# A change to a kernel

A Trainium2 kernel in raw Bass. Each change is traced through the code before it is run; then its result is given, and at the end why.

## The inputs

From the reference program:

~~~python
D_MODEL = 1024
BATCH = 1
SEQ = 512
DEPTH = 2
DEC_BATCH = 8
DEC_SEQ = 8
PAST_LEN = 256
PAGE_SIZE = 128
N_A = DEPTH // 2
N_B = DEPTH - N_A
CONV_W = 31
N_HEADS = 16
N_KV = 4
GROUP = N_HEADS // N_KV
HEAD_DIM = D_MODEL // N_HEADS
KV_W = N_KV * HEAD_DIM
Q_W = N_HEADS * HEAD_DIM
L_CMP = 32
STRIDE = 16
CMP_R = L_CMP // STRIDE
CMP_HID = 2 * HEAD_DIM
L_SEL = 64
TOP_N = 16
WINDOW = 512
Q_BLK = 128
D_FF = (8 * D_MODEL + 3 * 256 - 1) // (3 * 256) * 256
N_MOD = 6 * DEPTH + 4
EPS = 1e-6
FORCE = 1e3
NEG = -1e30
kernel_name = 'yoco_conformer_nsa_decoder_step'
~~~

The reference program's inputs, by name, type and shape:

~~~text
x_prompt: float32 [1, 512, 1024]
x_sample: float32 [8, 8, 1024]
cache_kv: float32 [20, 128, 4, 4, 64]
page_table: int32 [8, 2]
state_win: float32 [8, 256, 2, 4, 64]
state_conv: float32 [1, 8, 30, 1024]
c_prompt: float32 [1, 1024]
c_sample: float32 [8, 1024]
w_ada: float32 [1024, 16384]
b_ada: float32 [16384]
norm_g: float32 [2, 2, 1024]
conv_w_pw1: float32 [1, 1024, 2048]
conv_b_pw1: float32 [1, 2048]
conv_w_dw: float32 [1, 31, 1024]
conv_b_dw: float32 [1, 1024]
conv_ln_g: float32 [1, 1024]
conv_ln_b: float32 [1, 1024]
conv_w_pw2: float32 [1, 1024, 1024]
ffn_w_up: float32 [2, 1024, 5632]
ffn_w_down: float32 [2, 2816, 1024]
kv_norm_g: float32 [1024]
w_kv: float32 [1024, 1536]
w_cmp1: float32 [2, 32, 64, 128]
w_cmp2: float32 [2, 128, 64]
pe_cmp: float32 [2, 32, 64]
nsa_w_in: float32 [1, 1024, 1072]
nsa_w_o: float32 [1, 1024, 1024]
final_norm_g: float32 [1024]
~~~

## The kernel

This version passes the check below. Parts that the changes do not touch are left out, as marked.

~~~python
from contextlib import ExitStack
import concourse.bass as bass
from concourse import mybir
F32 = mybir.dt.float32
F32R = mybir.dt.float32r
I32 = mybir.dt.int32
ACT = mybir.ActivationFunctionType
ALU = mybir.AluOpType
AX = mybir.AxisListType
P = 128
D = 1024
DC = D // P
# ... lines 13 to 15 left out
T = TP + TS
# ... lines 17 to 32 left out
SLOPES = [2.0 ** (-8.0 * (h + 1) / NH) for h in range(NH)]
R_NG, R_B1, R_BDW, R_LNG, R_LNB, R_KVG, R_FING, R_PE, R_END = 0, 32, 48, 56, 64, 72, 80, 88, 120
NORMS = [(R_NG, 0, 1), (R_NG + 8, 3, 4), (R_KVG, 12, 13), (R_NG + 16, 6, 7), (R_NG + 24, 9, 10), (R_FING, 14, 15)]
GATES = [2, 5, 5, 8, 11, 11]
HALF_NORM = [1, 2, 4, 5]
HALF_RES = [0, 2, 3, 5]
UNITS = []
for _j in range(DC):
    UNITS += [("pw1", 0, DC, _j * P, P), ("pw1", 0, DC, D + _j * P, P)]
U_PW2 = len(UNITS)
UNITS += [("pw2", 0, DC, _m * P, P) for _m in range(DC)]
CONV_AT = {2 * j + 4: j for j in range(DC - 2)}
ROWS_AT = {2 * j + 2: j for j in range(DC - 1)}
def _ffn_units(layer):
    out = []
    for hf in range(2):
        for p in range(FHC):
            out += [(f"up{layer}", 0, DC, hf * FH + p * P, P), (f"up{layer}", 0, DC, FF + hf * FH + p * P, P)]
        out += [(f"down{layer}", hf * FH, FHC, m * P, P) for m in range(DC)]
    return out
U_FFN = [len(UNITS), 0]
UNITS += _ffn_units(0)
U_KV = len(UNITS)
UNITS += [("kv", 0, DC, _m * P, P) for _m in range(12)]
U_IN = len(UNITS)
UNITS += [("in", 0, DC, _m * P, P) for _m in range(DC)] + [("in", 0, DC, D, 3 * NH)]
U_WO = len(UNITS)
UNITS += [("wo", 0, DC, _m * P, P) for _m in range(DC)]
U_FFN[1] = len(UNITS)
UNITS += _ffn_units(1)
NU = len(UNITS)
F_UNITS = 2 * FHC + DC
STEPS = (CW + 3) // 4
RING = 3
LOOP_PAIRS = 3
LOOPS = FHC // LOOP_PAIRS
assert 2 * LOOP_PAIRS % RING == 0
STRIP = 512
N_STRIP = 16 * D // STRIP
STRIPS_FIRST = 4
ROW_BUF = [0, 1, 2, 3, 4, 5, 6]
ROW_BANK = [0, 1, 2, 0, 1, 2, 2]
# ... lines 75 to 83 stand in the diff
SMP_FRONT = [2, 6, 7, 9, 10, 11, 12, 13]
SMP_BACK = [3, 8, 8, 10, 12, 12, 14, 15]
def KVI(n):
    return PROMPTS[n]
def _blocks(n):
    i = KVI(n)[1]
    return [(2, 0)] + [(br, kb) for br in range(2) for kb in range(i + 1)]
def _back(n):
    steps = len(_blocks(n))
    out = []
    for x_ in range(0, steps, 2):
        out += [("turn", n, y) for y in range(x_, min(x_ + 2, steps))]
        if x_:
            out += [("prod", n, x_ - 2), ("prod", n, x_ - 1)]
    return out + [("prod", n, steps - 1)]
def _attention_plan():
    plan, items = [], []
    def put(m):
        plan.append(m)
        if m[0] == "s_prod" or m[0] == "prod" and m[2] == len(_blocks(m[1])) - 1:
            items.append(("sample" if m[0] == "s_prod" else "prompt", m[1]))
            plan.append(("out", len(items) - 1, 0))
    for j in range(len(PROMPTS) + 1):
        more = j < len(PROMPTS)
        new = [("score", j, a) for a in range(4)] + [("cmp", j, 0)] if more else []
        old = _back(j - 1) if j else [("s_gates", 0, 0), ("p_gates", 0, 0)] + [("vc", h, 0) for h in range(4)]
        seq = new[:1]
        for k in range(1, len(new)):
            seq += old[:1] + new[k:k + 1]
            old = old[1:]
        smp = []
        for b in range(NB):
            if SMP_BACK[b] == j:
                smp += [("s_turn", b, 0), ("s_turn", b, 1), ("s_prod", b, 0), ("s_oturn", b, 0)]
        for b in range(NB):
            if SMP_FRONT[b] == j:
                smp += [("s_keys", b, 0), ("s_keys", b, 1), ("s_score", b, 0), ("s_weigh", b, 0)]
        rest, n_old, n_smp = [], 0, 0
        while n_old < len(old) or n_smp < len(smp):
            if n_smp < len(smp) and (n_smp * max(len(old), 1) < n_old * len(smp) or n_old == len(old)):
                rest.append(smp[n_smp])
                n_smp += 1
# ... lines 126 to 139 left out
assert TURN[("s_gates", 0, 0)] % 2 == 0 and TURN[("p_gates", 0, 0)] % 2 == 1
# ... lines 141 to 146 left out
assert min(WO_AT) > SPLIT_WO
KV_SLOT = {4: 0, 5: 1, 8: 2, 9: 3, 0: 4, 1: 5, 2: 6, 3: 7, 6: 8, 7: 9, 10: 10, 11: 11}
def build(nc, a, o, c):
    ctx = ExitStack()
    with ctx:
# ... lines 152 to 172 left out
        Hh = at("Hh", [P, DC, T], rH, F32R)
        Hl = at("Hl", [P, DC, T], rH + DC * T * 4, F32R)
# ... lines 175 to 183 left out
        assert DC * (CW - 1 + TP) + DC * NB * (CW - 1 + NT) + DC * T <= 2 * FHC * T
        us4 = at("us4", [P, 4, (CW - 1 + NT) * NB], rF + (DC * (CW - 1 + TP) + DC * NB * (CW - 1 + NT) + DC * T) * 4)
        assert (DC * (CW - 1 + TP) + DC * NB * (CW - 1 + NT) + DC * T + 4 * NB * (CW - 1 + NT)) <= 2 * FHC * T
# ... lines 187 to 198 left out
        assert off + 2496 + 1920 <= rF + 2 * FHC * T * 4
        rR = region(RING * FHC * P * 4)
        raw = at("raw", [P, RING, FHC, P], rR)
        PTs = at("PTs", [P, 7, P], rR)
        Ps = at("Ps", [P, 2, 2, NKS], rR + FHC * P * 4)
        rW = region(2 * RING * FHC * P * 4)
        wh = at("wh", [P, RING, FHC, P], rW, F32R)
        wl = at("wl", [P, RING, FHC, P], rW + RING * FHC * P * 4, F32R)
        tabs = at("tabs", [P, NB, NKS], rW)
        KT = at("KT", [P, 2, 2, 2, P], rW + 26624)
        assert NB * NKS * 4 <= 10240 and 26624 + 4096 <= 2 * RING * FHC * P * 4
        mods = place("mods", [P, 16 * DC, 1 + NB])
        rA = region(RING_ADA * 4 * STRIP * 4)
        ada = at("ada", [P, RING_ADA, 4, STRIP], rA)
# ... lines 213 to 227 left out
        assert o3 + 1312 <= rA + RING_ADA * 4 * STRIP * 4
# ... lines 229 to 280 left out
        assert base[0] <= nc.sbuf_usable_end, (base[0], nc.sbuf_usable_end)
        ps = ctx.enter_context(nc.psum_tensor("ps", [P, 8, 512], F32))
        def tile(u, w=P):
            s = 2 * (u % RING)
# ... lines 285 to 291 left out
        def end_unit(g):
            return [U_PW2, U_FFN[0] + F_UNITS + 2 * FHC, U_WO, U_FFN[1] + F_UNITS + 2 * FHC][g] + DC - 2
        def row_of(s_):
            return ada_rows[s_ >= STRIPS_FIRST + 2][:, s_ % 4, :]
# ... lines 296 to 302 left out
        raw_in = [S(f"raw_in{i}") for i in range(RING)]
# ... lines 304 to 306 left out
        ada_used, ada_row, ada_tr, ada_ev = S("ada_used"), S("ada_row"), S("ada_tr"), S("ada_ev")
# ... lines 308 to 313 left out
        def load_unit(sp, u, shift=0):
            name, r0, K, c0, w = UNITS[u]
            slot = u % RING
            src = W[name][r0:r0 + K * P, :].rearrange("(c p) n -> p c n", p=P)
            sp.dma_start(raw[:, slot, 0:K, 0:w], src[:, :, bass.ds(c0 + shift, w)]).then_inc(raw_in[slot], 16)
        def load_ada(sp, n):
            if n >= RING_ADA:
                sp.wait_ge(ada_used, n - RING_ADA + 1)
            c0, k0 = ORDER[n // 2] * STRIP, n % 2 * 4
            sp.dma_start(ada[:, n % RING_ADA], wada[:, k0:k0 + 4, c0:c0 + STRIP]).then_inc(ada_in[n % RING_ADA], 16)
# ... lines 324 to 337 left out
                   8: [("hidden", 1)]}
        CMP_END = {2: [("bias", 0)], 3: [("turn", 1)], 4: [("turn", 3)], 5: [("keys", 0)], 6: [("turn", 5)],
                   7: [("turn", 7)], 8: [("keys", 1)], 9: [("pairs", 0)], 11: [("prompt", 0)]}
        RT_PLAN = {0: [], 1: [0], 2: [1, 2], 3: [3, 4], 4: [5, 6], 5: [7, 8], 6: [9, 10, 11], 7: [12, 13, 14]}
        def turned(eng, m):
            j = TURN[m]
            eng.wait_ge(S("pt_act") if j % 2 else S("pt_dve"), j // 2 + 1)
        def smp_done(eng):
            for par in range(2):
                mine = [b for b in range(NB) if TURN[("s_oturn", b, 0)] % 2 == par]
                if mine:
                    turned(eng, ("s_oturn", mine[-1], 0))
        block = ctx.enter_context(nc.Block())
        @block.sync
        def _(sp):
            sp.dma_start(ident[:], c["ident"]).then_inc(S("id_in"), 16)
            n_ada = 0
            def strips(n):
                nonlocal n_ada
                while n_ada < min(n, 2 * N_STRIP):
                    load_ada(sp, n_ada)
                    n_ada += 1
            u_next = 0
            def unit():
                nonlocal u_next
                if u_next >= RING:
                    sp.wait_ge(lo_ready, u_next - RING + 1)
                load_unit(sp, u_next)
                u_next += 1
            strips(4)
            unit()
            unit()
            strips(8)
            unit()
            strips(9)
            unit()
            strips(11)
            unit()
            strips(12)
            unit()
            strips(2 * (STRIPS_FIRST + STRIPS_AHEAD) + RING_ADA)
            for u in range(2, U_PW2):
# ... lines 380 to 386 stand in the diff
                while u_next < to:
# ... lines 388 to 397 stand in the diff
                    for b in range(NB):
                        if b < 2:
                            sp.wait_ge(tile_done, U_WO)
                        elif b == 2:
                            sp.wait_ge(S("gs_dve"), 2)
                            sp.wait_ge(S("pt_pe"), TURN[("p_gates", 0, 0)] + 1)
                        else:
                            sp.wait_ge(S("s_pv"), b - 2)
                        for pg in range(NPG):
                            page = sp.value_load(pgt[0:1, b * NPG + pg:b * NPG + pg + 1], min_val=0,
                                                 max_val=a["cache_kv"].shape[0] - 1)
                            n = PG // 2
                            sp.dma_start(Cs[b % 3][pg * n:(pg + 1) * n],
                                         page_rows[bass.ds(page, 1), :, :, 512:1024].rearrange("n q e f -> (n q) e f"))\
                                .then_inc(S(f"s_in{b % 3}"), 16)
                        sp.dma_start(Cw[b % 3][:], win_rows[b]).then_inc(S(f"s_in{b % 3}"), 16)
                    sp.wait_ge(S("s_pv"), NB)
                    plain(U_WO + RING)
                for hf in range(2):
                    u0 = U_FFN[layer] + hf * F_UNITS
                    plain(u0)
                    n = 2 * LOOP_PAIRS
                    with sp.Fori(0, LOOPS) as i:
                        for k in range(n):
                            sp.wait_ge(lo_ready, i * n + (u0 + k - RING + 1))
                            load_unit(sp, u0 + k, shift=i * (LOOP_PAIRS * P))
                    u_next = u0 + LOOPS * n
                    plain(u0 + F_UNITS)
            plain(NU)
        @block.gpsimd
        def _(pool):
            def load_rows(bk):
                if bk < 4:
                    src = a["x_prompt"][0, bk * P:(bk + 1) * P, :]
                elif bk == 4:
                    src = a["x_sample"].rearrange("b t d -> (b t) d")
                else:
                    src = a["state_conv"].rearrange("l b t d -> (l b t) d")[120 * (bk - 5):120 * (bk - 4), :]
                pool.dma_start(rows_in(bk), src).then_inc(S(f"xi_in{ROW_BUF[bk]}"), 16)
            for bk in range(5):
                load_rows(bk)
            wd = a["conv_w_dw"].rearrange("a w (c p) -> (a w c) p", p=P)
# ... lines 440 to 457 left out
            pool.wait_ge(ada_used, 2 * STRIPS_FIRST - 1)
            for bk in range(5, 7):
                load_rows(bk)
            pool.wait_ge(tile_done, U_PW2)
# ... lines 462 to 466 left out
            pool.wait_ge(tile_done, U_PW2 + 1)
            pool.wait_ge(ada_ev, 16 * DC)
# ... lines 469 to 550 left out
        def _(act):
            A = nc.scalar.activation
            def split_hi(u, ub=None):
# ... lines 554 to 556 left out
                if ub is None:
                    act.wait_ge(raw_in[u % RING], 16 * (u // RING + 1))
                    if u >= RING:
                        act.wait_ge(tile_done, u - RING + 1)
                else:
                    i, n = ub
                    act.wait_ge(raw_in[u % RING], i * (16 * n // RING) + 16 * (u // RING + 1))
                    act.wait_ge(tile_done, i * n + (u - RING + 1))
                A(wh[:, u % RING, 0:K, 0:w], raw[:, u % RING, 0:K, 0:w], ACT.Copy).then_inc(hi_ready, 1)
            def strip_out(s_, turned):
                if s_ is not None:
                    act.wait_ge(ada_used, 2 * s_ + 2)
                    if s_ >= 4:
                        act.wait_ge(ada_tr, s_ - 3)
                    A(row_of(s_), strip_bank(s_), ACT.Copy).then_inc(ada_row, 1)
                if turned is not None:
                    act.wait_ge(ada_tr, turned + 1)
                    for k in range(4):
                        q = 4 * ORDER[turned] + k
                        A(mods[:, q, :], ps[:, 7, 32 * k:32 * k + 9], ACT.Identity, bias=badaT[:, q:q + 1]).then_inc(ada_ev, 1)
# ... lines 577 to 595 left out
            def hi_half(g, h, cc):
# ... lines 597 to 599 left out
                dst = Hh if k < 5 else xf
                A(dst[:, cc, h * HT:h * HT + n], t2[:, cc % 2, h * HT:h * HT + n], ACT.Identity,
                  bias=mods[:, NORMS[k][1] * DC + cc, 0:1]).then_inc(S("n_hi"), 1)
            def end_stage(g):
# ... lines 604 to 625 left out
                else:
                    act.wait_ge(S("n_s"), 3 * g + 3)
                    A(Hh[:, :, TP:T], fs[:], ACT.Copy).then_inc(S("n_hi"), 1)
                for cc in range(DC):
                    hi_half(g, 1, cc)
            def norm3_hi():
# ... lines 632 to 634 left out
                A(Hh[:, :, TP:T], fs[:], ACT.Copy).then_inc(S("n3_hi"), 1)
                for cc in range(DC):
# ... lines 637 to 639 left out
                    A(Hh[:, cc, 0:TP], t2[:, cc % 2, 0:TP], ACT.Identity,
# ... lines 641 to 676 left out
            strip_out(0, None)
            square0(4, DC)
            strip_out(1, None)
            split_hi(0)
            act.wait_ge(S("vec_dve"), 3)
            strip_out(None, 0)
            split_hi(1)
            root0()
            strip_out(None, 1)
            strip_out(2, None)
            strip_out(None, 2)
            def norm0_smp(q):
                act.wait_ge(S("n0_s"), 3 * q + 3)
                A(Hh[:, 4 * q:4 * q + 4, TP:T], fs[:, 4 * q:4 * q + 4], ACT.Copy).then_inc(S("n0_hi"), 1)
            def norm0_hi(cc):
                act.wait_ge(S("n0_t"), cc + 1)
                A(Hh[:, cc, 0:TP], t2[:, cc % 2, 0:TP], ACT.Identity, bias=mods[:, cc, 0:1]).then_inc(S("n0_hi"), 1)
# ... lines 694 to 697 left out
            strip_out(3, None)
            norm0_hi(3)
            strip_out(None, 3)
# ... lines 701 to 717 left out
                          ACT.Copy).then_inc(S("us4_in"), 1)
            def sample_out(j):
                act.wait_ge(S("cs_pe"), j + 1)
                A(y[:, j, TP:T].rearrange("p (b t) -> p t b", b=NB), ps[:, conv_bank(j), 2 * P:2 * P + TS].rearrange("p (t b) -> p t b", b=NB),
                  ACT.Identity, bias=vT[:, R_BDW + j:R_BDW + j + 1]).then_inc(S("cs_ev"), 1)
            s_ = STRIPS_FIRST
            for j in range(DC):
                for k in range(2):
                    u = 2 * j + k
                    if STRIP_PLAN[u] > 1:
                        strip_out(s_, s_ - 1)
                        s_ += 1
                    if k == 1:
                        act.wait_ge(tile_done, u + 1)
                        if j >= 2:
                            act.wait_ge(tile_free, 2 * (j - 1))
                        else:
                            act.wait_ge(S("n0_lo"), 10)
                        A(halves(t2[:, j % 2, :]), tile(u), ACT.Sigmoid,
                          bias=vT[:, R_B1 + DC + j:R_B1 + DC + j + 1]).then_inc(S("sig"), 1)
                    if u == 1:
                        split_hi(3)
                        strip_out(s_, None)
                        for h in range(2):
                            block_out(6, h)
                        s_ += 1
                    if u:
                        split_hi(u + SPLIT_AHEAD)
                    if u in CONV_AT:
                        sample_out(CONV_AT[u])
                    if STRIP_PLAN[u]:
                        strip_out(s_, s_ - 1)
                        s_ += 1
                    if u in ROWS_AT:
                        sample_rows(ROWS_AT[u])
            act.wait_ge(S("up4_pad"), 1)
            act.wait_ge(tile_free, U_PW2)
            for g in range(4):
                for sh in range(4):
                    n = min(TP + 4 * STEPS - 4, CW - 1 + TP - sh)
                    A(up4[32 * sh:32 * sh + 32, g, 0:n], u_p[32 * g:32 * g + 32, DC - 1, sh:sh + n], ACT.Copy).then_inc(S("up4_in"), 1)
                if g == 1:
# ... lines 760 to 765 stand in the diff
            sample_out(DC - 1)
            act.wait_ge(S("cr_pe"), 1)
            A(stage[0:CW - 1, 0, :].rearrange("p (b f) -> p b f", b=2), ps[0:CW - 1, 0:2, :], ACT.Copy).then_inc(S("cr_ev"), 1)
            A(stage[0:TS, 1, :].rearrange("p (b f) -> p b f", b=2), ps[0:TS, 2:4, :], ACT.Copy).then_inc(S("cr_ev"), 1)
            def ln_squares(h, c0, c1):
                for cc in range(c0, c1):
                    act.wait_ge(S("ln_yc"), DC * h + cc + 1)
                    A(half(sqb[:, cc], h), half(y[:, cc], h), ACT.Square).then_inc(S("ln_sq"), 1)
            def ln_root(h):
                act.wait_ge(S("ln_ss"), h + 1)
                A(half(r, h), ps[:, 4 + h, 0:HT], ACT.Sqrt, scale=1.0 / D, bias=epst[:]).then_inc(S("ln_rms"), 1)
            def ln_hi(h):
                for cc in range(DC):
                    act.wait_ge(S("ln_t"), DC * h + cc + 1)
                    A(half(y[:, cc], h), half(t2[:, cc % 2], h), ACT.Silu, scale=vT[:, R_LNG + cc:R_LNG + cc + 1],
                      bias=vT[:, R_LNB + cc:R_LNB + cc + 1]).then_inc(S("ln_s"), 1)
                    act.wait_ge(S("ln_s"), DC * h + cc + 1)
                    A(half(Hh[:, cc], h), half(y[:, cc], h), ACT.Copy).then_inc(S("ln_hi"), 1)
            A(scrap[:], epst[:], ACT.Sqrt).then_inc(S("ln_tb"), 1)
            act.wait_ge(S("ln_pe"), DC)
            for h in range(2):
                A(half(mu, h), ps[:, 4 + h, 0:HT], ACT.Copy, scale=1.0 / D).then_inc(S("ln_mu"), 1)
            ln_squares(0, 0, DC)
# ... lines 789 to 809 stand in the diff
                    u0 = U_FFN[layer] + hf * F_UNITS
                    q0 = (2 * layer + hf) * FHC
                    for p in range(FHC):
                        ua, q = u0 + 2 * p, q0 + p
                        t = t2[:, q % 2, :]
                        act.wait_ge(tile_done, ua + 1)
                        split_hi(ua + SPLIT_AHEAD)
                        if q >= 2:
                            act.wait_ge(S("ff_lo"), q - 1)
                        A(halves(t), tile(ua), ACT.Silu).then_inc(S("ff_silu"), 1)
# ... lines 820 to 825 stand in the diff
                            square(1 + 2 * layer, m)
            end_stage(0)
            ffn(0)
            end_stage(1)
            def cmp_turn(b):
                act.wait_ge(S("ct_pe"), b + 1)
                if b == 4:
                    act.wait_ge(S("hs_pe"), 2)
                A(CPv[:, :, b % 4].rearrange("p f h n -> p h n f"),
                  ps[:, 7, :].rearrange("p (h n f) -> p h n f", h=NKV, f=8), ACT.Copy).then_inc(S("cp_act"), 1)
            def cmp_hidden(g2):
                n = 4 * NKV * NCS
                for t in range(2):
                    act.wait_ge(S("hs_pe"), 2 * g2 + t + 1)
                    if t == 0 and g2 == 1:
                        act.wait_ge(S("kc_pe"), 1)
                    dst = t2[:, 1, 0:n] if t == 0 else hv_s[:, g2 * n:(g2 + 1) * n]
                    A(dst, ps[:, 6 + t, 0:n], ACT.Silu, bias=peb[:, t:t + 1]).then_inc(S("hc"), 1)
            def cmp_bias():
                act.wait_ge(S("hp_pe"), 1)
                A(peb[:], ps[:, 6, 0:2], ACT.Copy).then_inc(S("hc"), 1)
                act.wait_ge(S("hc"), 1)
            def cmp_prompt(t):
                act.wait_ge(S("hp_pe"), 2 + t)
                A(hps[:, t, 0:G * NCP], ps[:, 6 + t, 0:G * NCP], ACT.Silu, bias=peb[:, t:t + 1]).then_inc(S("hc"), 1)
            def compress(steps):
                for what, arg in steps:
                    if what == "bias":
                        cmp_bias()
                    elif what == "turn":
                        cmp_turn(arg)
                    elif what == "hidden":
                        cmp_hidden(arg)
            for f in range(12):
                if f == 3:
                    act.wait_ge(S("n_lo"), 34)
                compress(CMP_MID.get(f, []))
                split_hi(U_KV + f + SPLIT_AHEAD)
                compress(CMP_END.get(f, []))
            def rows_out(k):
                tb, g3 = k // 3, k % 3
                n = P if tb < 4 else TS
# ... lines 868 to 971 left out
        def _(dve):
            V = nc.vector
            def split_lo(u):
# ... lines 975 to 978 left out
                V.tensor_tensor(wl[:, u % RING, 0:K, 0:w], raw[:, u % RING, 0:K, 0:w],
                                wh[:, u % RING, 0:K, 0:w].bitcast(F32), ALU.subtract).then_inc(lo_ready, 1)
            def per_seq(ap):
                return ap.unsqueeze(3).to_broadcast([P, DC, NB, NT])
            def coefficients(k, n):
                g0, sh, sc = NORMS[k]
                dve.wait_ge(ada_ev, 2 * max(4 * (sh + 1), 4 * (sc + 1)))
# ... lines 986 to 1020 left out
            def end_stage(g):
# ... lines 1022 to 1032 left out
                def low(h, cc):
                    n = HT if h == 0 else TP - HT
                    if k < 5:
                        dve.wait_ge(S("n_hi"), 17 * g + 9 * h + cc + 1)
                        V.scalar_tensor_tensor(Hl[:, cc, h * HT:h * HT + n], t2[:, cc % 2, h * HT:h * HT + n],
                                               mods[:, sh * DC + cc, 0:1], Hh[:, cc, h * HT:h * HT + n].bitcast(F32),
# ... lines 1039 to 1076 left out
                if k < 5:
                    dve.wait_ge(S("n_hi"), 17 * g + 9)
                    V.tensor_tensor(Hl[:, :, TP:T], fs[:], Hh[:, :, TP:T].bitcast(F32), ALU.subtract).then_inc(S("n_lo"), 1)
# ... lines 1080 to 1083 left out
            def norm3():
# ... lines 1085 to 1101 left out
                V.tensor_tensor(Hl[:, :, TP:T], fs[:], Hh[:, :, TP:T].bitcast(F32), ALU.subtract).then_inc(S("n3_lo"), 1)
                for cc in range(DC):
                    dve.wait_ge(S("n3_hi"), cc + 2)
                    V.scalar_tensor_tensor(Hl[:, cc, 0:TP], t2[:, cc % 2, 0:TP], mods[:, sh * DC + cc, 0:1],
                                           Hh[:, cc, 0:TP].bitcast(F32), ALU.add, ALU.subtract).then_inc(S("n3_lo"), 1)
# ... lines 1107 to 1157 left out
            def norm0(q):
                c4 = slice(4 * q, 4 * q + 4)
                dve.wait_ge(ada_ev, 8 * (q + 1))
# ... lines 1161 to 1178 left out
                def low(cc):
                    dve.wait_ge(S("n0_hi"), cc + q + 2)
                    V.scalar_tensor_tensor(Hl[:, cc, 0:TP], t2[:, cc % 2, 0:TP], mods[:, cc, 0:1],
                                           Hh[:, cc, 0:TP].bitcast(F32), ALU.add, ALU.subtract).then_inc(S("n0_lo"), 1)
# ... lines 1183 to 1185 left out
                V.tensor_tensor(Hl[:, c4, TP:T], fs[:, c4, :], Hh[:, c4, TP:T].bitcast(F32), ALU.subtract).then_inc(S("n0_lo"), 1)
# ... lines 1187 to 1251 left out
            dve.wait_ge(tile_free, U_PW2)
# ... lines 1253 to 1261 left out
                dve.wait_ge(S("ln_mu"), h + 1)
                for cc in range(DC):
                    V.tensor_tensor(half(y[:, cc], h), half(y[:, cc], h), half(mu, h), ALU.subtract).then_inc(S("ln_yc"), 1)
            def ln_t(h, cc):
                if cc >= 2:
                    dve.wait_ge(S("ln_s"), DC * h + cc - 1)
                V.tensor_tensor(half(t2[:, cc % 2], h), half(y[:, cc], h), half(r, h), ALU.mult).then_inc(S("ln_t"), 1)
            for h in range(2):
                dve.wait_ge(S("ln_rms"), h + 1)
                V.reciprocal(half(r, h), half(r, h)).then_inc(S("ln_r"), 1)
                dve.wait_ge(S("ln_r"), h + 1)
                dve.wait_ge(S("ln_yc"), 2 * DC)
                ln_t(h, 0)
                ln_t(h, 1)
                for cc in range(DC):
                    if cc + 2 < DC:
                        ln_t(h, cc + 2)
                    dve.wait_ge(S("ln_hi"), DC * h + cc + 1)
                    V.tensor_tensor(half(Hl[:, cc], h), half(y[:, cc], h), half(Hh[:, cc], h).bitcast(F32), ALU.subtract).then_inc(S("ln_lo"), 1)
            dve.wait_ge(ada_ev, 8 * 3)
            for m in range(DC - 2):
                residual(0, m, U_PW2 + m)
                split_lo(U_PW2 + m + SPLIT_AHEAD)
                add_square(0, m)
            def ffn(layer):
                for hf in range(2):
                    u0 = U_FFN[layer] + hf * F_UNITS
                    q0 = (2 * layer + hf) * FHC
                    for p in range(FHC):
                        q = q0 + p
                        split_lo(u0 + 2 * p + SPLIT_AHEAD)
                        dve.wait_ge(tile_done, u0 + 2 * p + 2)
                        dve.wait_ge(S("ff_silu"), q + 1)
                        t = halves(t2[:, q % 2, :])
                        V.tensor_tensor(t, tile(u0 + 2 * p + 1), t, ALU.mult).then_inc(tile_free, 2)
                        split_lo(u0 + 2 * p + 1 + SPLIT_AHEAD)
                        dve.wait_ge(S("ff_hi"), q + 1)
                        V.tensor_tensor(al[:, p, :], t2[:, q % 2, :], ah[:, p, :].bitcast(F32), ALU.subtract).then_inc(S("ff_lo"), 1)
                    dve.wait_ge(x_upd, DC * (1 + 3 * layer + hf))
                    for m in range(DC - 2 if hf else DC):
                        u = u0 + 2 * FHC + m
                        residual(1 + 3 * layer + hf, m, u)
# ... lines 1304 to 1310 stand in the diff
            dve.wait_ge(S("n_lo"), 34)
            def cmp_turn(b):
                dve.wait_ge(S("ct_pe"), b + 1)
                if b == 4:
                    dve.wait_ge(S("hs_pe"), 1)
                V.tensor_copy(CPk[:, :, b % 4].rearrange("p f h n -> p h n f"),
                              ps[:, 6, :].rearrange("p (h n f) -> p h n f", h=NKV, f=8)).then_inc(S("cp_dve"), 1)
            def cmp_keys(g2):
                dve.wait_ge(S("kc_pe"), g2 + 1)
                src = ps[0:64, 6, 0:4 * NKV * NCS].rearrange("p (b h n) -> p h b n", b=4, h=NKV)
                for par in range(2):
                    V.tensor_copy(kcT_s[64 * par:64 * par + 64, :, 4 * g2:4 * g2 + 4, :], src[:, par::2]).then_inc(S("kc_dve"), 1)
            def cmp_pairs():
                dve.wait_ge(S("cr_out"), 16 * (1 + NT))
                for th in range(2 * NKV):
                    for par in range(2):
                        src = kvT[64 * (th % 2):64 * (th % 2) + 64, KV_SLOT[th // 2], par:TP:2]
                        V.tensor_copy(P2[64 * par:64 * par + 64, :, th].rearrange("p f n -> p n f"),
                                      src.rearrange("p (n f) -> p n f", f=8)).then_inc(S("p2"), 1)
            def cmp_prompt_out():
                dve.wait_ge(S("kc_pe"), 3)
                for par in range(2):
                    V.tensor_copy(kcT_p[64 * par:64 * par + 64, :, :],
                                  ps[0:64, 6, 0:G * NCP].rearrange("p (h n) -> p h n", n=NCP)).then_inc(S("kc_dve"), 1)
                dve.wait_ge(S("kc_pe"), 4)
                V.tensor_copy(vc_p[0:NCP].rearrange("p h d -> p (h d)"), ps[0:NCP, 7, 0:NKV * HD]).then_inc(S("kc_dve"), 1)
            def compress(steps):
                for what, arg in steps:
                    if what == "turn":
                        cmp_turn(arg)
                    elif what == "keys":
                        cmp_keys(arg)
                    elif what == "pairs":
                        cmp_pairs()
            for f in range(12):
                u = U_KV + f
                compress(CMP_MID.get(f, []))
                dve.wait_ge(tile_done, u + 1)
                V.tensor_copy(halves(kvT[:, KV_SLOT[f], :]), tile(u)).then_inc(tile_free, 1)
                split_lo(u + SPLIT_AHEAD)
                if f == 9:
                    dve.wait_ge(tile_free, u + 1)
# ... lines 1353 to 1398 left out
            def weights(n):
# ... lines 1400 to 1411 left out
                if i == 0:
                    V.tensor_tensor(z, z, maskc[:].unsqueeze(1).to_broadcast([P, G, NCP]), ALU.mult).then_inc(S("zmask"), 1)
                    dve.wait_ge(S("zmask"), sum(KVI(k)[1] == 0 for k in range(n + 1)))
# ... lines 1415 to 1526 left out
        def _(pe):
# ... lines 1528 to 1530 left out
            def dense(u, hi, lo, ready=None, tiles=1, midway=None, ahead=None):
                K, w = UNITS[u][2], UNITS[u][4]
                pe.wait_ge(lo_ready, u + tiles)
                if u + tiles > RING:
                    pe.wait_ge(tile_free, u + tiles - RING)
                for k in range(K):
                    if ahead:
                        ahead(k)
                    if ready:
                        ready(k)
                    if midway and k == K // 2:
                        midway()
                    for v in range(u, u + tiles):
                        s = v % RING
                        for i, (wt, rt) in enumerate(((wh, hi), (wh, lo), (wl, hi))):
# ... lines 1546 to 1550 left out
            def strip_half(s_, hf):
                n = 2 * s_ + hf
                pe.wait_ge(ada_in[n % RING_ADA], 16 * (n // RING_ADA + 1))
                if hf == 0 and s_ >= 2:
                    pe.wait_ge(ada_row, s_ - (s_ == 2))
                if hf == 0 and s_ == 1:
                    pe.wait_ge(S("xi_dve"), 5)
                    pe.wait_ge(S("xi_act"), 5)
                for k in range(4):
                    for g in range(4):
                        last = M(strip_bank(s_)[32 * g:32 * g + 32], cpad[:, 4 * hf + k, :], ada[:, n % RING_ADA, k, g * P:g * P + P],
                                 start=(hf == 0 and k == 0), stop=(hf == 1 and k == 3))
                last.then_inc(ada_used, 1)
            def strip(s_):
                strip_half(s_, 0)
                strip_half(s_, 1)
            convs = 0
            def turn_strip(s_):
                pe.wait_ge(ada_row, s_ + 1)
                if convs:
                    pe.wait_ge(S("cs_ev"), convs)
                if s_:
                    pe.wait_ge(ada_ev, 4 * s_)
                tr(ps[:, 7, 0:P], row_of(s_)).then_inc(ada_tr, 1)
# ... lines 1575 to 1583 left out
            def block_of(u, k, h, hi, lo, K):
                s = u % RING
                for i, (wt, rt) in enumerate(((wh, hi), (wh, lo), (wl, hi))):
# ... lines 1587 to 1589 left out
            def last_pair(g, hi, lo):
                u0 = end_unit(g)
                K = UNITS[u0][2]
                for h in range(2):
                    for u in (u0, u0 + 1):
                        if h == 0:
                            pe.wait_ge(lo_ready, u + 1)
                            pe.wait_ge(tile_free, u + 1 - RING)
                        for k in range(K):
                            if h == 1 and u == u0 and k == 4:
                                stat_half(g, 0)
                            last = block_of(u, k, h, hi, lo, K)
                        last.then_inc(S("tile_half") if h == 0 else tile_done, 1)
            def first_three(g):
                u0 = end_unit(g) + 2
                pe.wait_ge(lo_ready, u0 + 2)
                pe.wait_ge(tile_free, u0 + 2 - RING)
                for k in range(DC):
# ... lines 1608 to 1610 left out
                    for u in (u0, u0 + 1):
                        block_of(u, k, 0, Hh, Hl, DC)
                pe.wait_ge(lo_ready, u0 + 3)
                pe.wait_ge(tile_free, u0 + 3 - RING)
                for k in range(DC):
                    block_of(u0 + 2, k, 0, Hh, Hl, DC)
                for k in range(DC):
                    pe.wait_ge(S("n_lo"), 17 * g + 9 + k + 1)
                    for u in (u0, u0 + 1):
                        last = block_of(u, k, 1, Hh, Hl, DC)
                        if k == DC - 1:
                            last.then_inc(tile_done, 1)
                for k in range(DC):
                    last = block_of(u0 + 2, k, 1, Hh, Hl, DC)
# ... lines 1625 to 1663 left out
            turn_strip(0)
            pe.wait_ge(S("st_a0"), 6)
            sum_chunk(sqb[:, 4, :], 4, S("st_c0"), DC - 3, bank=4)
            turn_strip(1)
            strip_half(2, 0)
            strip_half(2, 1)
            turn_strip(2)
# ... lines 1671 to 1676 left out
            def first_strips(k):
                if k == 1:
                    strip_half(3, 1)
                    turn_strip(3)
# ... lines 1681 to 1684 left out
            s_ = STRIPS_FIRST + STRIPS_AHEAD
            def next_strip():
                nonlocal s_
                strip(s_)
                turn_strip(s_ - 1)
                s_ += 1
            def sample_conv(j):
                pe.wait_ge(S("taps_in") if j < 2 else S("taps_dve"), j + 1 if j < 2 else j - 1)
                pe.wait_ge(S("us4_in") if j < DC - 1 else S("us4_dve"), 16 * (j + 1) if j < DC - 1 else 16)
                for i in range(STEPS):
                    for g in range(4):
                        last = M(ps[32 * g:32 * g + 32, conv_bank(j), 2 * P:2 * P + TS], taps4[:, j % 2, g, i, :],
                                 us4[:, g, 4 * i * NB:(4 * i + NT) * NB], start=(i == 0), stop=(i == STEPS - 1))
                last.then_inc(S("cs_pe"), 1)
            dense(0, Hh, Hl, normed0, tiles=2, ahead=first_strips)
            strip_half(4, 1)
            block_in(6)
            pe.wait_ge(S("xi_act"), 9)
            for u in range(2, U_PW2):
                dense(u, Hh, Hl, midway=next_strip if STRIP_PLAN[u] > 1 else None)
                if u in CONV_AT:
                    pe.wait_ge(ada_ev, 4 * (s_ - 1))
                    sample_conv(CONV_AT[u])
                    convs += 1
                if STRIP_PLAN[u]:
                    next_strip()
            pe.wait_ge(ada_ev, 4 * (s_ - 1))
            sample_conv(DC - 2)
            convs += 1
            next_strip()
            pe.wait_ge(tile_free, U_PW2)
            for cc in range(DC):
                tr(ps[0:CW - 1, cc // 4, (cc % 4) * P:(cc % 4 + 1) * P], u_p[:, cc, TP:TP + CW - 1])
            for cc in range(DC):
                last = tr(ps[0:TS, 2 + cc // 4, (cc % 4) * P:(cc % 4 + 1) * P],
                          u_s[:, cc, CW - 1:, :].rearrange("p t b -> p (t b)"))
            last.then_inc(S("cr_pe"), 1)
            def sum_y(cc):
                pe.wait_ge(S("cs_ev"), cc + 1)
                pe.wait_ge(S("conv"), (CW + 1) * (cc + 1))
                sum_chunk(y[:, cc, :], cc, S("ln_pe"), bank=4)
            for cc in range(DC - 2):
                sum_y(cc)
            pe.wait_ge(S("taps_dve"), DC - 2)
            pe.wait_ge(S("up4_in"), 16)
            pe.wait_ge(S("cs_ev"), DC - 1)
            pe.wait_ge(ada_ev, 4 * (s_ - 1))
            for i in range(STEPS):
                for g in range(4):
# ... lines 1734 to 1740 stand in the diff
            pe.wait_ge(S("cs_ev"), DC)
            pe.wait_ge(S("pc_ev"), 1)
            sum_chunk(y[:, DC - 1, :], DC - 1, S("ln_pe"), bank=4)
            for h in range(2):
                pe.wait_ge(S("ln_mu"), 2)
                for cc in range(DC):
# ... lines 1747 to 1753 stand in the diff
                pe.wait_ge(lo_ready, u0 + 2)
                for h in range(2):
                    for k in range(DC):
                        pe.wait_ge(S("ln_lo"), DC * h + k + 1)
                        for u in (u0, u0 + 1):
                            last = block_of(u, k, h, Hh, Hl, DC)
                            if h == 1 and k == DC - 1:
                                last.then_inc(tile_done, 1)
# ... lines 1762 to 1771 stand in the diff
                    dense(u0, hi, lo, ready, tiles=tiles)
# ... lines 1773 to 1785 stand in the diff
                    q0 = (2 * layer + hf) * FHC
                    if hf == 0:
# ... lines 1788 to 1793 stand in the diff
            ffn(0)
            w1s = (w1k, w1v)
            def cmp_bias():
                pe.wait_ge(S("w1_in"), 32)
                pe.wait_ge(S("st_rms"), 5)
                for t in range(2):
                    for j in range(LC // 2):
                        last = M(ps[:, 6, t:t + 1], w1s[t][:, j, :], vT[:, R_PE + 16 * t + j:R_PE + 16 * t + j + 1],
                                 start=(j == 0), stop=(j == LC // 2 - 1))
                last.then_inc(S("hp_pe"), 1)
                pe.wait_ge(S("hc"), 1)
            def cmp_turn(b):
                pe.wait_ge(S(f"cc_in{b % 2}"), 64 * (b // 2 + 1))
                if b:
                    pe.wait_ge(S("cp_dve"), b)
                    pe.wait_ge(S("cp_act"), b)
                if b == 4:
                    pe.wait_ge(S("kc_dve"), 2)
                    pe.wait_ge(S("hc"), 3)
                for t in range(2):
                    for h in range(NKV):
                        last = tr(ps[:, 6 + t, h * P:(h + 1) * P], Cb[b % 2][:, NKV * t + h].rearrange("p e d -> p (e d)"))
                last.then_inc(S("ct_pe"), 1)
            def cmp_hidden(g2):
                pe.wait_ge(S("cp_dve"), 4 * g2 + 4)
                pe.wait_ge(S("cp_act"), 4 * g2 + 4)
                n = 4 * NKV * NCS
                for t, cp in enumerate((CPk, CPv)):
                    for j in range(LC // 2):
                        last = M(ps[:, 6 + t, 0:n], w1s[t][:, j, :],
                                 cp[:, j % 8].rearrange("p b h n -> p (b h) n")[:, :, j // 8:j // 8 + NCS],
                                 start=(j == 0), stop=(j == LC // 2 - 1))
                    last.then_inc(S("hs_pe"), 1)
            def cmp_keys(g2):
                n = 4 * NKV * NCS
                pe.wait_ge(S("hc"), 2 + 2 * g2)
                M(ps[0:HD, 6, 0:n], w2t[:, 0, :], t2[:, 1, 0:n], start=True, stop=True).then_inc(S("kc_pe"), 1)
            def cmp_prompt():
                pe.wait_ge(S("p2"), 16)
                pe.wait_ge(S("kc_dve"), 4)
                pe.wait_ge(S("hc"), 5)
                for t in range(2):
# ... lines 1836 to 1861 left out
            for f in range(12):
                if f >= RING:
                    dense(U_KV + f, Hh, Hl, midway=lambda: compress(CMP_MID.get(f, [])))
# ... lines 1865 to 1873 left out
            dense(U_IN, Hh, Hl, normed3, tiles=RING, midway=cmp_prompt_out)
            pe.wait_ge(S("kc_dve"), 7)
            for t in range(DC + 1):
                if t >= RING:
                    dense(U_IN + t, Hh, Hl)
# ... lines 1879 to 2053 left out
            updated(U_WO, Oh, Ol, 2, None, RING)
# ... lines 2055 to 2126 left out
~~~

## The check

Each version is built for the chip and then run in the instruction-level simulator with its race detector on. The run must end, and the outputs must be finite and agree with the reference within bounds. A version can fail by a data race, a semaphore race, a deadlock, NaN or inf, wrong values, a read of memory that it has not written, or a refusal by the build. The simulator fills memory that was never written with NaN and refuses most reads of bytes that still belong to an earlier tile.

## Change 1, to the kernel above

~~~diff
--- before.py
+++ after.py
@@ -75,9 +75,10 @@
 ORDER = [0, 2, 1, 3] + list(range(4, N_STRIP))
 STRIPS_AHEAD = 1
 STRIP_PLAN = [0, 0, 2, 2] + [1, 2] * 5 + [1, 1]
-STRIPS_TAIL, STRIPS_LN, STRIPS_PW2 = 1, 2, 3
+STRIPS_TAIL = 1
+STRIPS_FFN, FFN_PAIR = 5, 2
 assert len(STRIP_PLAN) == U_PW2
-assert STRIPS_FIRST + STRIPS_AHEAD + sum(STRIP_PLAN) + STRIPS_TAIL + STRIPS_LN + STRIPS_PW2 == N_STRIP
+assert STRIPS_FIRST + STRIPS_AHEAD + sum(STRIP_PLAN) + STRIPS_TAIL + STRIPS_FFN == N_STRIP
 RING_ADA = 3
 PROMPTS = [(0, 1), (0, 3), (1, 3), (1, 1), (2, 1), (0, 2), (2, 3), (0, 0),
            (3, 3), (1, 0), (1, 2), (2, 0), (2, 2), (3, 1), (3, 2), (3, 0)]
@@ -380,7 +381,7 @@
                 if u < U_PW2 - 1:
                     unit()
                 strips(n_ada + 2 * STRIP_PLAN[u])
-            strips(2 * (N_STRIP - STRIPS_PW2) + RING_ADA)
+            strips(2 * (N_STRIP - STRIPS_FFN))
             assert u_next == U_PW2 + RING
             def plain(to):
                 nonlocal u_next
@@ -388,10 +389,6 @@
                     sp.wait_ge(lo_ready, u_next - RING + 1)
                     load_unit(sp, u_next)
                     u_next += 1
-            for m in range(STRIPS_PW2):
-                plain(U_PW2 + RING + 1 + m)
-                strips(n_ada + 2)
-            assert n_ada == 2 * N_STRIP
             for layer in range(2):
                 if layer:
                     plain(U_WO)
@@ -760,6 +757,9 @@
                     sample_out(DC - 2)
             strip_out(s_, s_ - 1)
             s_ += STRIPS_TAIL
+            strip_out(None, s_ - 1)
+            for n in range(2 * s_, 2 * s_ + RING_ADA):
+                load_ada(act, n)
             act.wait_ge(S("pc_pe"), 1)
             A(y[:, DC - 1, 0:TP], ps[:, 7, 0:TP], ACT.Identity,
               bias=vT[:, R_BDW + DC - 1:R_BDW + DC]).then_inc(S("pc_ev"), 1)
@@ -789,21 +789,12 @@
             ln_squares(1, 0, 4)
             ln_root(0)
             ln_squares(1, 4, DC)
-            strip_out(s_, s_ - 1)
-            s_ += 1
             ln_root(1)
             ln_hi(0)
-            strip_out(s_, s_ - 1)
-            s_ += 1
             ln_hi(1)
             for m in range(DC - 2):
                 split_hi(U_PW2 + m + SPLIT_AHEAD)
                 square(0, m)
-                if m < STRIPS_PW2:
-                    strip_out(s_, s_ - 1)
-                    s_ += 1
-                elif m == STRIPS_PW2:
-                    strip_out(None, N_STRIP - 1)
             def ffn(layer):
                 act.wait_ge(S("n_lo"), 17 * (1 if layer == 0 else 3))
                 for hf in range(2):
@@ -820,6 +811,11 @@
                         split_hi(ua + 1 + SPLIT_AHEAD)
                         act.wait_ge(tile_free, ua + 2)
                         A(ah[:, p, :], t, ACT.Copy).then_inc(S("ff_hi"), 1)
+                        if layer == 0 and hf == 0 and 0 <= p - FFN_PAIR <= STRIPS_FFN:
+                            n = N_STRIP - STRIPS_FFN + p - FFN_PAIR
+                            strip_out(n if n < N_STRIP else None, n - 1 if p > FFN_PAIR else None)
+                            for k in range(2 * n + RING_ADA, min(2 * n + RING_ADA + 2, 2 * N_STRIP)):
+                                load_ada(act, k)
                     for m in range(DC - 2 if hf else DC):
                         split_hi(u0 + 2 * FHC + m + SPLIT_AHEAD)
                         if hf:
@@ -1304,7 +1300,7 @@
                         split_lo(u + SPLIT_AHEAD)
                         if hf:
                             add_square(1 + 2 * layer, m)
-            dve.wait_ge(ada_ev, 4 * N_STRIP)
+            dve.wait_ge(ada_ev, 4 * (N_STRIP - STRIPS_FFN))
             end_stage(0)
             ffn(0)
             end_stage(1)
@@ -1734,7 +1730,8 @@
                     last = M(ps[32 * g:32 * g + 32, 7, 0:TP], taps4[:, (DC - 1) % 2, g, i, :], up4[:, g, 4 * i:4 * i + TP],
                              start=(i == 0), stop=(i == STEPS - 1))
             last.then_inc(S("pc_pe"), 1)
-            pe.wait_ge(ada_row, s_)
+            turn_strip(s_ - 1)
+            pe.wait_ge(ada_ev, 4 * s_)
             sample_conv(DC - 1)
             convs += 1
             sum_y(DC - 2)
@@ -1747,7 +1744,6 @@
                     pe.wait_ge(S("ln_sq"), DC * h + cc + 1)
                     last = M(ps[:, 4 + h, 0:HT], ones[:], half(sqb[:, cc], h), start=(cc == 0), stop=(cc == DC - 1))
                 last.then_inc(S("ln_ss"), 1)
-            next_strip()
             pe.wait_ge(S("cr_ev"), 2)
             def first_pw2():
                 u0 = U_PW2
@@ -1762,10 +1758,8 @@
                     pe.wait_ge(lo_ready, u0 + 3)
                     for k in range(DC):
                         last = block_of(u0 + 2, k, h, Hh, Hl, DC)
-                    if h == 0:
-                        next_strip()
                 last.then_inc(tile_done, 1)
-            def updated(u0, hi, lo, g, ready, tiles, strips=0, begin=None):
+            def updated(u0, hi, lo, g, ready, tiles, begin=None):
                 if begin:
                     begin()
                 else:
@@ -1773,13 +1767,9 @@
                 for m in range(DC if g is None else DC - 2):
                     if m >= tiles:
                         dense(u0 + m, hi, lo)
-                    if tiles - 1 <= m < tiles - 1 + strips:
-                        next_strip()
-                    elif strips and m == tiles - 1 + strips:
-                        turn_strip(N_STRIP - 1)
                 if g is not None:
                     last_pair(g, hi, lo)
-            updated(U_PW2, Hh, Hl, 0, None, RING, STRIPS_PW2, first_pw2)
+            updated(U_PW2, Hh, Hl, 0, None, RING, first_pw2)
             def ffn(layer):
                 for hf in range(2):
                     u0 = U_FFN[layer] + hf * F_UNITS
@@ -1788,6 +1778,12 @@
                         first_three(2 * layer)
                     for p in range(RING * (hf == 0), 2 * FHC):
                         dense(u0 + p, Hh, Hl)
+                        if layer == 0 and hf == 0 and p % 2 and 0 <= p // 2 - FFN_PAIR <= STRIPS_FFN:
+                            n = N_STRIP - STRIPS_FFN + p // 2 - FFN_PAIR
+                            if n < N_STRIP:
+                                strip(n)
+                            if p // 2 > FFN_PAIR:
+                                turn_strip(n - 1)
                     def ready(cc):
                         pe.wait_ge(S("ff_lo"), q0 + cc + 1)
                     updated(u0 + 2 * FHC, ah, al, 1 + 2 * layer if hf else None, ready, 1)
~~~

### Trace

1. The diff, hunk by hunk.
- Constants: STRIPS_LN and STRIPS_PW2 go; STRIPS_FFN = 5 and FFN_PAIR = 2 come; the sum assert changes.
- sync: the target of the last `strips(...)` changes, and the three pw2 load rounds are removed.
- scalar, tail: `strip_out(None, s_ - 1)` plus RING_ADA loads of `ada` on the act queue (`ada_in`, `ada_used`).
- scalar, LN and pw2: the strip_outs are removed.
- scalar, ffn: strip_out and further act loads for pairs 2 to 7.
- vector: `ada_ev` threshold before end_stage(0) drops.
- tensor, tail: `turn_strip(s_ - 1)` and an `ada_ev` wait replace the `ada_row` wait (PSUM bank 7).
- tensor, LN, pw2 and `updated`: next_strip calls are removed.
- tensor, ffn: strips and turns after odd units.

2. Constants. N_STRIP = 16 * 1024 / 512 = 32. STRIP_PLAN sums to 4 + 15 + 2 = 21. 4 + 1 + 21 + 1 + 5 = 32, so the assert holds; its length is 4 + 10 + 2 = 16 = U_PW2. This closes.

3. Strip index. On scalar, s_ starts at 4, gains 1 at u == 1 and 21 over the plan, giving 26; `strip_out(26, 25)`, then s_ = 27. On PE, s_ starts at 5, gains 21, giving 26; `next_strip()` after sample_conv(DC - 2) does strip(26) and turn_strip(25), leaving 27. The two agree.

4. Sync loads. The ramp ends at `strips(2 * (STRIPS_FIRST + STRIPS_AHEAD) + RING_ADA)`: n_ada = 13, loads 0 to 12. The loop runs `strips(n_ada + 2 * STRIP_PLAN[u])` for u = 2 to 15. First trips: u = 2 gives 17, u = 3 gives 21. A middle trip, u = 8 (plan 1), moves 33 to 35. By u = 14 n_ada is 53, and u = 15 gives 55. The total is 13 + 42 = 55, loads 0 to 54. Then `strips(2 * (N_STRIP - STRIPS_FFN))` asks for 54. The helper is `while n_ada < min(n, 2 * N_STRIP)`, and 55 < 54 is false, so it does nothing. Sync has issued load 54.

5. Scalar loads. `for n in range(2 * s_, 2 * s_ + RING_ADA): load_ada(act, n)` with s_ = 27 gives n = 54, 55, 56. Is load 54 issued twice? Yes: by sync at u = 15 and by scalar in the tail. Both write `ada[:, 54 % 3]`, slot 0, and both add 16 to ada_in[0].

6. Does anything order the two? Sync's copy waits `ada_used >= 52`. Scalar's also waits 52 inside load_ada; before it, strip_out(26, ..) waits ada_used 54 and strip_out(None, 26) waits ada_tr 27. Those come from PE, whose strip halves have waited on ada_in only through load 53. For slot 0 the last such wait is load 51, at 16 * 18 = 288. The wait that would observe sync's load 54, at 16 * 19 = 304, belongs to strip_half(27, 0), which runs later in the ffn. So scalar issues its write with no observed completion of sync's write. The Trainium skill's DMA page says that nothing orders DMAs on the 16 engines except the completion semaphore, and that the issuing queue is no substitute. Sync has later unit loads, and none proves load 54 landed before the scalar issue. Two unordered writes to SBUF slot 0 remain, though they carry the same bytes.

7. Consequence for the semaphore. Loads 0, 3, ..., 54 are 19 loads, 304; the duplicate makes 320. Load 57 uses slot 0 and its consumer waits for 16 * 20 = 320. That wait can be met by the two copies of load 54 before load 57 lands. So half 57 (strip 28, second half) may read the weights of load 54. The 304 wait is also one that either copy's increments can meet. This is a second fault, met later in time than the write pair.

8. PE tail and bank 7. PE runs the prompt conv `M(ps[32 * g:32 * g + 32, 7, 0:TP], ...)`, increments pc_pe, and then the new turn_strip(26) does `tr(ps[:, 7, 0:P], row_of(26))`. Its waits are ada_row 27, cs_ev 7 and ada_ev 104; none is pc_ev. Does scalar read the conv first? Its program order is strip_out(None, 26), which waits ada_tr 27, then the loads, then `act.wait_ge(S("pc_pe"), 1)` and the read of `ps[:, 7, 0:TP]`. So the transpose always lands first, over columns 0 to 127 of the conv result. The access is ordered through ada_tr, so it is no race, but y[:, 7, 0:128] receives modulation values: wrong on every schedule.

9. Does that new turn deadlock? Scalar reaches strip_out(26, 25) after sample_out(DC - 2) and the up4 copies. PE's ada_row 27 comes from that, and cs_ev 7 from sample_out(DC - 2). Scalar's wait for ada_tr 27 needs nothing that scalar does after it. `pe.wait_ge(ada_ev, 4 * s_)` = 108 is met by strip_out(None, 26). No cycle shows.

10. Ffn strips. Pairs p = 2 to 7 give n = 27 to 32. On PE, p = 2 runs strip(27); p = 3 runs strip(28) and turn_strip(27); p = 7 runs turn_strip(31). Scalar does strip_out(27, None), then strip_out(28, 27), and finally strip_out(None, 31). Its loads at n = 27 are 57 and 58, at n = 30 they are 63 alone, and at 31 none: with sync's, 64 different loads in total. Load 58 waits ada_used 56, met by strip(27). The order fits, so no hang is seen here.

11. Vector threshold: 4 * 27 = 108 covers mods columns through strip 26. With ORDER plain from 4 on, that is columns 0 to 107, norms up to index 13; NORMS[0] pairs for end_stage(0) use k = 1 (3, 4) and gate 2, below 108. Later columns 108 to 127 belong to index 14 and 15 (R_FING) and half of 13 (R_KVG's scale). Those consumers wait ada_ev through `coefficients`, by 2 * max(...), for the printed lines. This closes as far as printed.

12. Weighing. Two faults are certain: the doubly issued load 54, and the clobbered bank 7 columns. The second produces finite wrong numbers that only the final comparison would show. The first is a pair of unordered DMA writes to the same slot, met during the run as scalar issues load 54, with the semaphore confusion following at the ffn strips. The forecast is a failure reported as a data race on the `ada` slot; a semaphore race is the next likeliest label, and wrong values would follow if neither were reported.

Verdict before the run: it fails with a data race (chance of passing: 3 in 100).

### Result

The version failed with a data race.

~~~text
RaceCondition: Single-core race (core 0)
WRITE(ada_80) without proper synchronization with prior op WRITE(ada_80) that updates ada_in0 to 304, but this WRITE only waited on ada_in0 >= 288. Both are SDMA packets (numbered per (queue, engine) ring, over the whole run, in the order their producers registered them): prior is packets on HWDGE queue of SP (qSPDynamicHW) engines 0,1,2,3,4,5,6,7,8,9,10,11,12,13,14,15 (#74 on engine 0); current is packets on HWDGE queue of Activation (qActDynamicHW) engines 0,1,2,3,4,5,6,7,8,9,10,11,12,13,14,15 (#10 on engine 0): different DMA queues, and nothing but a waited semaphore orders packets across q [cut]
Prior Instruction I-293 :  SP DMACopy wait:S[ada_used]>=52 out=[dt.float32@ada_80_set:[[6144, 128], [512, 4], [1, 512]]] in=[dt.float32@in_w_ada_dram_set+13824:[[16384, 128], [2097152, 4], [1, 512]]] queue=qSPDynamicHW mode=Copy oob_is_err=True cce_op=AluOpType.bypass single_packet=False ant_dge_precooked=True  update:S[ada_in0]+=16
Current Instruction I-2148 : ACT DMACopy wait:S[ada_used]>=52 out=[dt.float32@ada_80_set:[[6144, 128], [512, 4], [1, 512]]] in=[dt.float32@in_w_ada_dram_set+13824:[[16384, 128], [2097152, 4], [1, 512]]] queue=qActDynamicHW mode=Copy oob_is_err=True cce_op=AluOpType.bypass single_packet=False ant_dge_precooked=True  update:S[ada_in0]+=16
~~~

## Trying a fix

Steps 5 and 6 found it: SP I-293 and ACT I-2148 both issue load 54 into slot 0, ACT having waited only `ada_in0 >= 288`. ACT must start at 55. Step 8's bank 7 overwrite also needs mending: here turn 26, and its evacuation, are put before the prompt convolution.

~~~diff
--- before.py
+++ after.py
@@ -759,5 +759,5 @@
             s_ += STRIPS_TAIL
             strip_out(None, s_ - 1)
-            for n in range(2 * s_, 2 * s_ + RING_ADA):
+            for n in range(2 * s_ + 1, 2 * s_ + RING_ADA):
                 load_ada(act, n)
             act.wait_ge(S("pc_pe"), 1)
@@ -1725,5 +1725,6 @@
             pe.wait_ge(S("up4_in"), 16)
             pe.wait_ge(S("cs_ev"), DC - 1)
-            pe.wait_ge(ada_ev, 4 * (s_ - 1))
+            turn_strip(s_ - 1)
+            pe.wait_ge(ada_ev, 4 * s_)
             for i in range(STEPS):
                 for g in range(4):
@@ -1731,6 +1732,4 @@
                              start=(i == 0), stop=(i == STEPS - 1))
             last.then_inc(S("pc_pe"), 1)
-            turn_strip(s_ - 1)
-            pe.wait_ge(ada_ev, 4 * s_)
             sample_conv(DC - 1)
             convs += 1
~~~

SP now issues loads 0 to 54 and ACT 55 to 63, so slot 0 reaches 304 once. The turn waits `ada_row` 27, and the convolution starts only at `ada_ev` 108; ACT reaches both without `pc_pe`, so no cycle arises. `sample_conv(DC - 1)` still follows the `ada_row` 27 wait. The main risk is in left-out lines: `ada_rows` or `cpad` may share bytes with FFN tiles now that strips run there. A pass is somewhat likelier than not. Chance of passing: 62 in 100.

The patched version passed the check.

The run bears out both edits together; neither was tested alone, and the patched version was not run on a chip. The patch cures both faults and keeps the FFN strips. "ACT must start at 55" is too strong: capping sync's loop at 54 would also serve. The dead line `strips(2 * (N_STRIP - STRIPS_FFN))` still asks for fewer loads than are out.

## Why change 1 failed

The rule that decides the case, stated by the message and by the Trainium skill's DMA page, is that DMAs on different queues are ordered only by a waited completion semaphore. Before the change one counter on sync, `n_ada`, issued every load once, so no second queue could repeat one.

On a chip the extra increments let a later wait pass early, so old weights may be read; the overwritten bank 7 is wrong there regardless.

The trace in hindsight. The forecast was right. Steps 4 to 6 decided it. One slip, in step 11: "NORMS[0] pairs for end_stage(0) use k = 1 (3, 4)"; (3, 4) stands in `NORMS[1]`, while `NORMS[0]` holds (0, 1). The same step rests partly on left-out lines, the calls of `coefficients`. Step 8's second fault follows from the code but was not reported, and no run had it alone; the patched version lacks it, since `turn_strip(s_ - 1)` and its `ada_ev` wait now precede the convolution. Step 7's semaphore fault goes with the duplicate.

To carry over. When a stream of DMA loads is split between two issuing queues, run the first queue's counter to its final value, and check that the second starts exactly there, since a request for fewer than already issued does nothing.
